# A change to a kernel

A Trainium2 kernel in Tile. Each change is traced through the code before it is run; then its result is given, and at the end why.

## The inputs

From the reference program:

~~~python
D_MODEL = 1024
BATCH = 1
SEQ = 2048
DEPTH = 1
CHUNK = 64
EPS = 1e-6
GDN_HEADS = 4
GDN_DK = 128
GDN_DV = 128
GDN_CONV = 4
GDN_QK = GDN_HEADS * GDN_DK
GDN_W = GDN_HEADS * GDN_DV
MLSTM_HEADS = 4
MLSTM_DH = 64
MLSTM_CONV = 4
MLSTM_W = MLSTM_HEADS * MLSTM_DH
S5_GROUPS = 16
S5_GROUP_CH = 16
S5_STATE = 64
S5_W = S5_GROUPS * S5_GROUP_CH
D_MIX = GDN_W + MLSTM_W + S5_W
D_FF = 2816
FFN_CONV = 3
IN_SPLITS = (GDN_QK, GDN_QK, GDN_W, GDN_W, GDN_HEADS, GDN_HEADS,
             MLSTM_W, MLSTM_W, MLSTM_W, MLSTM_W, MLSTM_HEADS, MLSTM_HEADS,
             S5_W)
D_IN = sum(IN_SPLITS)
kernel_name = 'hybrid_gdn_mlstm_s5_parallel_heads'
_first_inputs = setup_inputs
_narrow_inputs = setup_inputs
~~~

The reference program's inputs, by name, type and shape:

~~~text
x: float32 [1, 2048, 1024]
norm1_w: float32 [1, 1024]
w_in: float32 [1, 1024, 3344]
gdn_conv_w: float32 [1, 4, 1536]
gdn_a_log: float32 [1, 4]
gdn_dt_bias: float32 [1, 4]
gdn_norm_w: float32 [1, 128]
mlstm_conv_w: float32 [1, 4, 512]
mlstm_i_bias: float32 [1, 4]
mlstm_f_bias: float32 [1, 4]
mlstm_norm_w: float32 [1, 64]
s5_lam_re: float32 [1, 16, 64]
s5_lam_im: float32 [1, 16, 64]
s5_log_step: float32 [1, 16, 64]
s5_b_re: float32 [1, 16, 64, 16]
s5_b_im: float32 [1, 16, 64, 16]
s5_c_re: float32 [1, 16, 16, 64]
s5_c_im: float32 [1, 16, 16, 64]
s5_d: float32 [1, 256]
s5_w_glu: float32 [1, 256, 256]
w_out: float32 [1, 1024, 1024]
norm2_w: float32 [1, 1024]
w_up: float32 [1, 1024, 5632]
ffn_conv_w: float32 [1, 3, 5632]
ffn_conv_b: float32 [1, 5632]
w_down: float32 [1, 2816, 1024]
final_norm_w: float32 [1024]
~~~

## The kernel

This version passes the check below. Parts that the changes do not touch are left out, as marked.

~~~python
from contextlib import ExitStack
import concourse.bass as bass
import concourse.tile as tile
from concourse import mybir
from concourse._compat import with_exitstack
F32 = mybir.dt.float32
F32R = mybir.dt.float32r
I32 = mybir.dt.int32
AF = mybir.ActivationFunctionType
ALU = mybir.AluOpType
AX = mybir.AxisListType
SB = bass.MemoryType.SB
# ... lines 13 to 15 left out
L = 2048
DM = 1024
KD = DM // P
BT = 512
NB = L // BT
# ... lines 21 to 43 left out
        self.wr, self.rd, self.table, self.slots = {}, {}, None, {}
# ... lines 45 to 82 left out
        for k, (end, by) in log.get(name, {}).items():
# ... lines 84 to 153 left out
class Hybrid:
    def __init__(self, ctx, tc, ins, cst, out, dbg=None):
        self.ctx, self.tc, self.nc = ctx, tc, tc.nc
# ... lines 157 to 162 left out
    def pool(self, name, side=None, space=None, ctx=None):
        kw = {}
        if side is not None:
            kw["side"] = side
        if space is not None:
            kw["space"] = space
        else:
            kw["reuse_waits"] = "tile"
        p = (ctx or self.ctx).enter_context(self.tc.tile_pool(name=name, bufs=1, **kw))
        return Pool(self.clock, p, "ps" if space == PSUM else name)
# ... lines 173 to 194 left out
    def setup(self):
# ... lines 196 to 199 left out
        self.ps = self.pool("ps", space=PSUM, ctx=self.pctx)
        self.ident = cp.tile([P, P], F32, name="ident")
        S.dma_start(out=self.ident, in_=self.cst_d[C_ID])
    def params(self):
# ... lines 204 to 257 left out
        self.gr_d = [self.dram.tile([16, P], F32, name=f"gr{b}") for b in range(NB)]
        self.cr_d = [self.dram.tile([16, P], F32, name=f"cr{b}") for b in range(NB)]
# ... lines 260 to 283 left out
    def phase_a_pools(self):
        rt = "right"
        self.rctx, self.lctx = ExitStack(), ExitStack()
        self.hp = self.pool("hp", side=rt, ctx=self.rctx)
        self.wp = self.pool("wp", side=rt, ctx=self.rctx)
        self.cv = self.pool("cv", side=rt, ctx=self.rctx)
        self.x_pool()
        self.tp = self.pool("tp", ctx=self.lctx)
        self.gp = self.pool("gp", ctx=self.lctx)
# ... lines 293 to 295 left out
        self.w_order = [c for b in range(NB) for _, _, c in self.ops_a(b)]
        self.w_raw, self.w_rdy = [], []
        self.w_next = self.w_two = 0
        self.ones = self.tp.tile([P, P], F32, name="ones")
        self.V.memset(self.ones, 1.0)
        self.halo, self.hcon, self.htmp = [self.cv.tile([P, 16, 3], F32, name=nm) for nm in ("halo", "hcon", "htmp")]
        self.htap = self.cv.tile([P, 3, 16], F32, name="htap")
        self.Sst = [self.gp.tile([P, P], F32, tag=f"S{h}", bufs=2, name="S") for h in range(H)]
        for t in self.Sst:
            self.V.memset(t, 0.0)
    def x_pool(self):
        self.xctx = ExitStack()
        self.xp = self.pool("xp", side="right", ctx=self.xctx)
    def mlstm_pool(self):
        self.mp = self.pool("mp", ctx=self.lctx)
        self.Cst = self.mp.tile([P, 2, 65], F32, name="Cst")
        self.V.memset(self.Cst, 0.0)
        self.mst = self.mp.tile([P, 4], F32, name="mst", tag="mst", bufs=2)
        self.V.memset(self.mst, 0.0)
        self.ve = self.mp.tile([P, H, 65], F32, name="ve")
        self.V.memset(self.ve[:, :, 64:65], 1.0)
        self.qz = self.mp.tile([P, 2, 2, BT], F32, name="qz")
        self.G.memset(self.qz, 0.0)
    def w_load(self):
        if self.w_next >= len(self.w_order):
            return
        c = self.w_order[self.w_next]
        self.w_next += 1
        t = self.wp.tile([P, KD, P], F32, tag="wr", bufs=2, name="wr")
        if c is None:
            self.G.memset(t, 0.0)
            for j, c0 in enumerate((2048, 3080)):
                self.S.dma_start(out=t[:, :, 8 * j:8 * j + 8],
                                 in_=self.w_in[:, c0:c0 + 8].rearrange("(k p) c -> p k c", p=P))
        else:
            self.S.dma_start(out=t, in_=self.w_in[:, c:c + P].rearrange("(k p) c -> p k c", p=P))
        self.w_raw.append(t)
    def w_split(self):
        while self.w_raw:
            yield self.w_raw[0], lambda: len(self.w_rdy) + self.w_two < 2, "wh", "wl"
            w = self.w_raw.pop(0)
            hi = self.wp.tile([P, KD, P], F32R, tag="wh", bufs=3, name="wh")
            lo = self.wp.tile([P, KD, P], F32R, tag="wl", bufs=3, name="wl")
            self.split(hi, lo, w)
            self.w_rdy.append((hi, lo))
            self.w_load()
    def x_load(self, i):
        t = i % NCB
        if t == 0:
            self.X = self.xp.tile([P, NCB, DM], F32, tag="x", bufs=1, name="xt")
        self.S.dma_start(out=self.X[:, t, :], in_=self.ins["x"][0, i * P:(i + 1) * P, :])
        self.xq.append(self.X[:, t, :])
    def square_sums(self, xt, ss, junk):
        for j in range(2):
            self.A.activation(out=junk, in_=xt[:, j * 512:(j + 1) * 512], func=AF.Square, accum_out=ss[:, j:j + 1])
    def inv_rms(self, out, ss, t):
        V = self.V
        V.tensor_tensor(out=t, in0=ss[:, :, 0], in1=ss[:, :, 1], op=ALU.add)
        V.tensor_scalar(out=t, in0=t, scalar1=1.0 / DM, scalar2=EPS, op0=ALU.mult, op1=ALU.add)
        self.rsqrt(out, t, ss[:, :, 0])
    def x_first(self):
        ss = self.xp.tile([P, NCB, 2], F32, tag="ss", bufs=2, name="ss")
        rs = self.xp.tile([P, 2, NCB], F32, tag="rs", bufs=2, name="rs")
        for t in range(NCB):
            junk = self.xp.tile([P, 512], F32, tag="junk", bufs=1, name="junk")
            self.square_sums(self.xq[t], ss[:, t, :], junk)
            if t % 2:
                self.inv_rms(rs[:, 0, t - 1:t + 1], ss[:, t - 1:t + 1, :], rs[:, 1, t - 1:t + 1])
        for t, x in enumerate(self.xq):
            r = rs[:, 0, t:t + 1]
            if t < 2:
                self.A.activation(out=x, in_=x, func=AF.Copy, scale=r)
            else:
                self.V.tensor_scalar(out=x, in0=x, scalar1=r, scalar2=None, op0=ALU.mult)
        self.xdone = 0
# ... lines 371 to 377 stand in the diff
            junk = self.xp.tile([P, 512], F32, tag="junk", bufs=1, name="junk")
            self.square_sums(self.xq[tt], ss[:, tt, :], junk)
            yield self.xq[tt], 1.0
        self.inv_rms(rs[:, 0, :], ss, rs[:, 1, :])
        for tt in range(NCB):
            yield rs, 0.5
            xt = self.xq[tt]
            self.A.activation(out=xt, in_=xt, func=AF.Copy, scale=rs[:, 0, tt:tt + 1])
        for k in range(KD):
            yield self.xq[-1], "sd", 2.0
            ps = self.ps.tile([P, NCB, P], F32, tag="sd", bufs=3, name="psx")
            for j, x in enumerate(self.xq):
                self.T.transpose(out=ps[:, j, :], in_=x[:, k * P:(k + 1) * P], identity=self.ident)
            self.A.activation(out=self.X[:, :, k * P:(k + 1) * P], in_=ps, func=AF.Copy, scale=self.n1w[k])
        self.xdone = b
    def to_channels(self, xs, k, wcol, hi, lo, psum):
        ps = self.ps.tile([P, 4, P], F32, tag=psum[0], bufs=psum[1], name="psx")
        for j, x in enumerate(xs):
            self.T.transpose(out=ps[:, j, :], in_=x[:, k * P:(k + 1) * P], identity=self.ident)
        flat = ps.rearrange("p a b -> p (a b)")
        self.A.activation(out=hi, in_=flat, func=AF.Copy, scale=wcol)
        self.V.scalar_tensor_tensor(out=lo, in0=flat, scalar=wcol, in1=f32(hi), op0=ALU.mult, op1=ALU.subtract)
    def norm1(self, n, ps, w):
        hi, lo = self.h_tiles()
        self.hT = (hi, lo)
        prod = self.proj(ps, *w)
        for k in range(KD):
            yield "sd", lambda: self.drained >= min(n - 1 + k, n)
            self.to_channels(self.xq, k, self.n1w[k], hi[k], lo[k], ("sd", self.bufs["sd"]))
            if k > 1:
# ... lines 408 to 413 stand in the diff
    def h_tiles(self):
        return ([self.hp.tile([P, BT], F32R, tag=f"hh{k}", name="hh") for k in range(KD)],
                [self.hp.tile([P, BT], F32R, tag=f"hl{k}", name="hl") for k in range(KD)])
    def norm_next(self, b, n):
        hi, lo = [], []
        self.hN = (hi, lo)
        yield lambda: self.xdone >= b
        yield self.X
        for k in range(KD):
            yield lambda: self.kdone > k
            hi.append(self.hp.tile([P, BT], F32R, tag=f"hh{k}", name="hh"))
            lo.append(self.hp.tile([P, BT], F32R, tag=f"hl{k}", name="hl"))
            v = lambda t: t.rearrange("p (j t) -> p j t", j=NCB)
            x = self.X[:, :, k * P:(k + 1) * P]
# ... lines 428 to 436 stand in the diff
        for k in range(KD):
            yield lambda: len(lo) > k
            yield lo[k]
            self.mm(ps, (wh[:, k, :], wl[:, k, :], hi[k], lo[k]), k == 0, k == KD - 1)
    def last_two(self, b, n, ops, take, follow):
# ... lines 442 to 450 stand in the diff
            for p in pr:
                yield next(p[3])
            self.kdone = k + 1
        self.w_two = 0
        for kind, i, ps, g in pr:
            for _ in g:
                pass
            follow(kind, i, ps)
    def proj(self, ps, wh, wl):
        hi, lo = self.hT
        yield from self.mm3(ps, [(wh[:, k, :], wl[:, k, :], hi[k], lo[k]) for k in range(KD)])
    def post(self, steps):
        i = self.posts
        self.posts += 1
        yield lambda: self.posted >= i - 1
        yield from steps
        self.posted += 1
    def halo_sums(self):
        V = self.V
        if self.hblock == 1:
            for t in range(3):
                V.tensor_copy(out=self.htap[:, t, 0:12], in_=self.par[:, 16 + t * 12:28 + t * 12])
                V.tensor_copy(out=self.htap[:, t, 12:16], in_=self.par[:, 64 + t * 4:68 + t * 4])
        tap = lambda t, n: self.htap[:, t, :].unsqueeze(2).to_broadcast([P, 16, n])
        V.tensor_tensor(out=self.hcon, in0=self.halo, in1=tap(0, 3), op=ALU.mult)
        for t, n in ((1, 2), (2, 1)):
            V.tensor_tensor(out=self.htmp[:, :, 0:n], in0=self.halo[:, :, t:3], in1=tap(t, n), op=ALU.mult)
            V.tensor_tensor(out=self.hcon[:, :, 0:n], in0=self.hcon[:, :, 0:n], in1=self.htmp[:, :, 0:n], op=ALU.add)
    def conv4(self, b, ps, ci, taps, out):
        V, A = self.V, self.A
        yield "acc"
        if self.hblock < b:
            self.hblock = b
            self.halo_sums()
        acc = self.cv.tile([P, BT], F32, tag="acc", bufs=3, name="acc")
        A.activation(out=acc, in_=ps, func=AF.Copy, scale=taps[3])
        if b + 1 < NB:
            A.activation(out=self.halo[:, ci, :], in_=ps[:, BT - 3:BT], func=AF.Copy)
        yield acc
        for d in (1, 2, 3):
            V.scalar_tensor_tensor(out=acc[:, d:BT], in0=ps[:, 0:BT - d], scalar=taps[3 - d], in1=acc[:, d:BT],
                                   op0=ALU.mult, op1=ALU.add)
        if b:
            V.tensor_tensor(out=acc[:, 0:3], in0=acc[:, 0:3], in1=self.hcon[:, ci, :], op=ALU.add)
        self.drained += 1
        yield acc
        for o, sl in out:
            A.activation(out=o, in_=acc[sl, :], func=AF.Silu)
    def follow(self, b, kind, i, ps, st):
        A = self.A
        yield ps
        if kind in "qkv":
            t = self.tp.tile([P, BT], F32, tag="g" + kind, bufs=Q_BUFS if kind == "q" else 4, name="g" + kind)
            ci = 4 * "qkv".index(kind) + i
            yield from self.conv4(b, ps, ci, self.gcw[ci], [(t, slice(0, P))])
            st["tiles"][i].append(t)
            return
        if kind == "mq":
            yield from self.conv4(b, ps, 12 + i, self.mcw[i], [(self.qz[0:64, i, 0, :], slice(0, 64)),
                                                            (self.qz[64:128, i, 1, :], slice(64, 128))])
            return
        if kind == "mk":
            yield from self.conv4(b, ps, 14 + i, self.mcw[2 + i], [(st["mk"][:, i, :], slice(0, P))])
            return
        if kind in "gu":
            yield "acc"
            t = self.cv.tile([P, BT], F32, tag="acc", bufs=3, name="gu")
        if kind == "g":
            A.activation(out=t, in_=ps, func=AF.Copy)
            self.add_side(self.gates(b, t, st), True)
        elif kind == "u":
            us = t.rearrange("p (t n) -> p t n", t=8)
            A.activation(out=us, in_=ps.rearrange("p (n t) -> p t n", t=8), func=AF.Copy)
        elif kind == "z":
            t = self.tp.tile([P, BT], F32, tag="gz", bufs=Z_BUFS, name="gz")
            A.activation(out=t, in_=ps, func=AF.Silu)
            st["z"][i].append(t)
        elif kind == "mv":
            A.activation(out=st["mv"][:, i, :], in_=ps, func=AF.Copy)
        else:
            A.activation(out=st["mo"][:, i, :], in_=ps, func=AF.Sigmoid)
            if i == 1:
                self.ml_live.append(Side(self.mlstm(b, st["mk"], st["mv"], st["mo"], st)))
        self.drained += 1
        if kind == "g":
            yield lambda: "s" in st
        elif kind == "u":
            yield t
            self.S.dma_start(out=self.u_d[i * P:(i + 1) * P, :, b * 64:(b + 1) * 64], in_=us)
            if b == NB // 2 - 1 and i == 1:
                self.add_side(self.s5_part([(self.s5_run, (0, 128, 1))]))
            if b == NB - 1 and i == 1:
                self.xctx.close()
                self.add_side(self.s5_part([(self.s5_run, (128, 128, 4)), (self.s5_glu, ())]))
    @staticmethod
    def ops_a(b):
        qkv = [[(n, h, 512 * j + h * P) for j, n in enumerate("qkv")] for h in range(H)]
        z = [[("z", h, 1536 + h * P)] for h in range(H)]
        m = [(n, j, 2056 + 256 * i + j * P) for i, n in enumerate(("mq", "mk", "mv", "mo")) for j in range(2)]
        ops = [("g", 0, None), ("u", 0, 3088), ("u", 1, 3216)]
        unit = {"m": m}
        for h in range(H):
            unit.update({"0123"[h]: qkv[h], "abcd"[h]: z[h]})
        return sum((unit[c] for c in ORDER[b]), ops)
    def main_a(self):
        self.posts = self.posted = self.drained = self.hblock = n = 0
        for b in range(NB):
            st = {"tiles": [[] for _ in range(H)], "z": [[] for _ in range(H)]}
            def take(kind, i, n):
                if kind == "q":
                    yield lambda: len(self.gdn_live) < 4
# ... lines 562 to 568 stand in the diff
                yield lambda: self.w_rdy
                w = self.w_rdy.pop(0)
                if n == 0:
                    yield lambda: self.xdone >= b
                    yield tuple(self.xq)
                tag = f"b{n % 3}"
                yield w[1], tag, lambda: self.drained >= n - 2
                return w, self.ps.tile([P, BT], F32, tag=tag, bufs=1, name="ps" + kind)
            def follow(kind, i, ps):
                self.add_side(self.post(self.follow(b, kind, i, ps, st)))
                if kind == "v":
                    self.gdn_live.append(Side(self.gdn(b, i, st["tiles"][i], st["z"][i], st)))
            ops = [op[:2] for op in self.ops_a(b)]
            last = ops[-2:] if b < NB - 1 else []
            for kind, i in ops[:len(ops) - len(last)]:
                w, ps = yield from take(kind, i, n)
                if kind == "g":
                    yield from self.norm1(n, ps, w) if b == 0 else self.proj_next(ps, *w)
                else:
                    yield from self.proj(ps, *w)
                n += 1
                follow(kind, i, ps)
            if last:
                yield from self.last_two(b, n, last, take, follow)
                n += 2
    def decay(self):
        w = [self.const.tile([P, 4], F32, name=f"sw{i}") for i in range(3)]
        wi = self.const.tile([P, 4], I32, name="swi")
        self.exp(self.na, self.al, w[0], w[1], w[2], wi)
        self.V.tensor_scalar(out=self.na, in0=self.na, scalar1=-1.0, scalar2=None, op0=ALU.mult)
    def gates(self, b, gs, gt):
        V, A, S, T = self.V, self.A, self.S, self.T
        gp = self.tp
        yield gs, "sd"
        pt = self.ps.tile([P, NCB, P], F32, tag="sd", bufs=3, name="pt")
        for c in range(NCB):
            T.transpose(out=pt[:, c, :], in_=gs[:, c * P:(c + 1) * P], identity=self.ident)
        gt["s"] = True
        shp = [P, NCB, 16]
        tl = lambda nm, dt=F32, bufs=1, s=shp: gp.tile(s, dt, tag="G" + nm, bufs=bufs, name="G" + nm)
        y, ay, e, n, r, q, ii = tl("y"), tl("ay"), tl("e"), tl("n"), tl("r"), tl("q"), tl("ii", I32)
        bc = lambda a: a.unsqueeze(1).to_broadcast(shp)
        V.tensor_tensor(out=y, in0=pt[:, :, 0:16], in1=bc(self.gb), op=ALU.add)
        V.tensor_tensor(out=y, in0=y, in1=bc(self.sg), op=ALU.mult)
        V.scalar_tensor_tensor(out=ay, in0=y, scalar=-1.0, in1=y, op0=ALU.mult, op1=ALU.min)
        self.exp(e, ay, n, r, q, ii)
        if b == 0:
            self.decay()
        yield e
        V.tensor_scalar(out=n, in0=e, scalar1=2.0, scalar2=None, op0=ALU.add)
        V.reciprocal(out=n, in_=n)
        V.tensor_tensor(out=n, in0=n, in1=e, op=ALU.mult)
        V.tensor_tensor(out=r, in0=n, in1=n, op=ALU.mult)
        V.tensor_scalar(out=q, in0=r, scalar1=2.0 / 17, scalar2=None, op0=ALU.mult)
        for c in (15, 13, 11, 9, 7, 5, 3):
            V.scalar_tensor_tensor(out=q, in0=q, scalar=2.0 / c, in1=r, op0=ALU.add, op1=ALU.mult)
        V.scalar_tensor_tensor(out=q, in0=q, scalar=2.0, in1=n, op0=ALU.add, op1=ALU.mult)
        yield q
        V.scalar_tensor_tensor(out=q, in0=y, scalar=0.0, in1=q, op0=ALU.max, op1=ALU.add)
        beta = tl("beta", bufs=2, s=[P, H, NCB])
        yb = y[:, :, 0:4].rearrange("p c h -> p h c")
        eb = e[:, :, 0:4].rearrange("p c h -> p h c")
        t0 = tl("t0", s=[P, H, NCB])
        V.tensor_scalar(out=t0, in0=yb, scalar1=0.0, scalar2=None, op0=ALU.is_ge)
        V.scalar_tensor_tensor(out=beta, in0=eb, scalar=-1.0, in1=t0, op0=ALU.add, op1=ALU.mult)
        V.tensor_scalar(out=t0, in0=eb, scalar1=1.0, scalar2=None, op0=ALU.add)
        V.reciprocal(out=t0, in_=t0)
        V.scalar_tensor_tensor(out=beta, in0=beta, scalar=1.0, in1=t0, op0=ALU.add, op1=ALU.mult)
        gf = tl("gf", s=[P, 32])
        V.tensor_tensor(out=gf[:, 0:16].rearrange("p (h c) -> p h c", c=NCB),
                        in0=q[:, :, 4:8].rearrange("p c h -> p h c"),
                        in1=self.na.unsqueeze(2).to_broadcast([P, H, NCB]), op=ALU.mult)
        V.tensor_scalar(out=gf[:, 16:32].rearrange("p (c h) -> p c h", h=H), in0=q[:, :, 12:16],
                        scalar1=-1.0, scalar2=None, op0=ALU.mult)
# ... lines 643 to 677 left out
    def gdn(self, b, h, tiles, gz, gt):
# ... lines 679 to 688 left out
        side = lambda nm: self.ps.tile(sh, F32, tag="sd", bufs=3, name="sd_" + nm)
        hside = lambda nm: side(nm).rearrange("p c t -> p (c t)")[:, 0:256].rearrange("p (c t) -> p c t", c=NCB)
# ... lines 691 to 698 left out
        pk = side("k")
# ... lines 700 to 719 left out
        pq = side("q")
# ... lines 721 to 729 left out
        gk = side("gk")
# ... lines 731 to 748 left out
        gq = side("gq")
# ... lines 750 to 761 left out
        pv = side("v")
# ... lines 763 to 769 left out
        pt = side("pt")
# ... lines 771 to 774 left out
        for lev in range(1, NM):
# ... lines 776 to 795 left out
            pt = side("pt")
# ... lines 797 to 806 left out
        p1 = side("p1")
# ... lines 808 to 834 left out
        po = side("o")
# ... lines 836 to 853 left out
        pt = side("py")
# ... lines 855 to 861 left out
    def mlstm(self, b, kT, vT, og, gt):
# ... lines 863 to 972 left out
        self.ml_busy = False
        self.ml_done += 1
    def s5_setup(self, pool):
# ... lines 976 to 1102 left out
        S.dma_start(out=self.toep_d, in_=zero.unsqueeze(1).to_broadcast([P, NG, P]))
        x2 = tl("x2", s3)
        NQ = 4
        for q0 in range(0, NG, NQ):
            sl = slice(q0, q0 + NQ)
            bq = lambda x: x[:, sl].unsqueeze(2).to_broadcast([P, NQ, 16])
            qt = lambda nm, n: pool.tile([P, NQ, n, 16], F32, tag="t_" + nm, bufs=2, name="t_" + nm)
            CA, IT = qt("CA", 9), qt("IT", 8)
            yield {"V": LEAD, "G": LEAD}
            for k in range(9):
                todo = [(V, CA[:, :, k, :], C1, C2, x1)]
                if k < 8:
                    todo.append((G, IT[:, :, 7 - k, :], BB1, BB2, x2))
                for e, o, p1, p2, xx in todo:
                    e.tensor_tensor(out=o, in0=p1[:, sl], in1=bq(Ar[:, :, k]), op=M)
                    e.tensor_tensor(out=xx[:, sl], in0=p2[:, sl], in1=bq(Ai[:, :, k]), op=M)
                    e.tensor_tensor(out=o, in0=o, in1=xx[:, sl], op=AD)
                if k % 4 == 3:
                    yield {"V": LEAD, "G": LEAD}
            for g0 in range(0, NQ, 4):
                yield IT, CA, "sd"
                pi = self.ps.tile([P, 4, P], F32, tag="sd", bufs=3, name="pi")
                pk = self.ps.tile([P, 4, P], F32, tag="sd", bufs=3, name="pk")
                for g in range(g0, g0 + 4):
                    T.transpose(out=pi[:, g - g0, :], in_=IT[:, g].rearrange("p t h -> p (t h)"), identity=self.ident)
                for g in range(g0, g0 + 4):
                    T.matmul(out=pk[0:16, g - g0, :], lhsT=BB1[:, q0 + g, :],
                             rhs=CA[:, g, 0:8, :].rearrange("p m j -> p (m j)"), start=True, stop=True)
                A.activation(out=IT[:, g0:g0 + 4].rearrange("p g t h -> p g (t h)"), in_=pi, func=AF.Copy)
                KT = ctk("t_KT")
                A.activation(out=KT[0:16], in_=pk[0:16], func=AF.Copy)
                yield KT
                for t in range(8):
                    S.dma_start(out=self.toep_d[16 * t:16 * t + 16, q0 + g0:q0 + g0 + 4, 16 * t:P],
                                in_=KT[0:16, :, 0:P - 16 * t])
            S.dma_start(out=self.inj_d[:, sl, :], in_=IT.rearrange("p g t h -> p g (t h)"))
            S.dma_start(out=self.ca_d[:, sl, :], in_=CA[:, :, 1:9, :].rearrange("p g m j -> p g (m j)"))
        tt(self.r8, er, er, M)
        tt(self.r8, self.r8, self.r8, M)
        tt(self.r8, self.r8, self.r8, M)
        c0, s0 = cs, si
        for k in range(3):
            tt(a, c0, c0, M)
            tt(b_, s0, s0, M)
            tt(z, c0, s0, M)
            tt(self.c8, a, b_, SB)
            ts(self.s8, z, 2.0, M)
            c0, s0 = self.c8, self.s8
        ts(self.s8[64:128], self.s8[64:128], -1.0, M)
        rot = bcr.rearrange("p (g i e n) -> p g i e n", g=NG, i=2, e=2)
        base = [self.c8, self.s8]
        for i in range(2):
            C, Sn = rot[:, :, i, 0, :], rot[:, :, i, 1, :]
            V.memset(C[:, :, 0], 1.0)
            V.memset(Sn[:, :, 0], 0.0)
            V.tensor_copy(out=C[:, :, 1], in_=base[0])
            V.tensor_copy(out=Sn[:, :, 1], in_=base[1])
            k = 2
            while k <= 16:
                h = k // 2
                cm, sm = (a, b_) if k < 16 else (cr, ci)
                tt(cm, C[:, :, h], C[:, :, h], M)
                tt(z, Sn[:, :, h], Sn[:, :, h], M)
                tt(cm, cm, z, SB)
                tt(sm, C[:, :, h], Sn[:, :, h], M)
                ts(sm, sm, 2.0, M)
                if k < 16:
                    bk = lambda x: x.unsqueeze(2).to_broadcast([P, NG, k])
                    for o, a1, a2, op in ((C, cm, sm, SB), (Sn, sm, cm, AD)):
                        tt(x1[:, :, 0:k], C[:, :, 0:k], bk(a1), M)
                        tt(x2[:, :, 0:k], Sn[:, :, 0:k], bk(a2), M)
                        tt(o[:, :, k:2 * k], x1[:, :, 0:k], x2[:, :, 0:k], op)
                k *= 2
            base = [cr, ci]
# ... lines 1177 to 1189 stand in the diff
        more = n0 + N < L // 8
        W = N + 1 if more else N
        NI = -(-W // 16)
        tl = lambda nm, b=1, w=N: ep.tile([P, QG, w], F32, tag="e_" + nm, bufs=b, name="e_" + nm)
        chunks = lambda d, g: d[16 * g:16 * g + 16, :, n0:n0 + N].rearrange("h t n -> t h n")
        def table(nm, b, w, d, g0):
            t = tl(nm, b, w)
            S.dma_start(out=t, in_=d[:, g0:g0 + QG, :])
            return t
        def load(g0):
            U = tl("U", 2)
            for g in range(QG):
                S.dma_start(out=U[:, g, :], in_=chunks(self.u_d, g0 + g))
            return U, table("inj", 2, P, self.inj_d, g0), table("rot", 1, 64, self.rot_d, g0)
        yield 1.0
        nxt = load(0)
        for g0 in range(0, 16, QG):
            U, inj, rot = nxt
            toep, ca = table("toep", 1, P, self.toep_d, g0), table("ca", 1, P, self.ca_d, g0)
            yield rot, "e_X"
            Cr, Sr, x1, x2, Z, X = [tl(nm, 1, NI * 16) for nm in ("Cr", "Sr", "x1", "x2", "Z", "X")]
            i0 = n0 // 16
            sq = [P, NI, 16]
            for g in range(QG):
                v = lambda t: t[:, g, :].rearrange("p (i j) -> p i j", j=16)
                hi = [rot[:, g, 32 + 16 * e + i0:32 + 16 * e + i0 + NI].unsqueeze(2).to_broadcast(sq)
                      for e in range(2)]
                lo = [rot[:, g, 16 * e:16 + 16 * e].unsqueeze(1).to_broadcast(sq) for e in range(2)]
                for e, o, a1, a2, t1, t2, op in ((V, Cr, 0, 1, x1, x2, SB), (G, Sr, 1, 0, Z, X, AD)):
                    e.tensor_tensor(out=v(t1), in0=hi[0], in1=lo[a1], op=M)
                    e.tensor_tensor(out=v(t2), in0=hi[1], in1=lo[a2], op=M)
                    e.tensor_tensor(out=v(o), in0=v(t1), in1=v(t2), op=op)
            yield Cr, Sr, U, inj, "sd"
            if g0 + QG < 16:
                nxt = load(g0 + QG)
            pi = self.ps.tile([P, QG, N], F32, tag="sd", bufs=3, name="pi")
            for g in range(QG):
                T.matmul(out=pi[:, g, :], lhsT=inj[:, g, :], rhs=U[:, g, :], start=True, stop=True)
            sw = x2
            A.activation(out=sw[0:64, :, 0:N], in_=pi[64:128], func=AF.Copy)
            A.activation(out=sw[64:128, :, 0:N], in_=pi[0:64], func=AF.Copy)
            V.tensor_copy(out=Z[:, :, 0], in_=self.s5c[:, g0:g0 + QG])
            V.tensor_tensor(out=Z[:, :, 1:W], in0=pi[:, :, 0:W - 1], in1=Cr[:, :, 1:W], op=M)
            yield sw
            V.tensor_tensor(out=x1[:, :, 1:W], in0=sw[:, :, 0:W - 1], in1=Sr[:, :, 1:W], op=M)
            V.tensor_tensor(out=Z[:, :, 1:W], in0=Z[:, :, 1:W], in1=x1[:, :, 1:W], op=AD)
            for g in range(QG):
                V.tensor_tensor_scan(out=X[:, g, 0:W], data0=self.r8[:, g0 + g:g0 + g + 1].to_broadcast([P, W]),
                                     data1=Z[:, g, 0:W], initial=0.0, op0=M, op1=AD)
            if more:
                V.tensor_copy(out=self.s5c[:, g0:g0 + QG], in_=X[:, :, N])
            yield X
            Xn, Zn, xn = X[:, :, 0:N], Z[:, :, 0:N], x1[:, :, 0:N]
            A.activation(out=xn[0:64], in_=Xn[64:128], func=AF.Copy)
            A.activation(out=xn[64:128], in_=Xn[0:64], func=AF.Copy)
            V.tensor_tensor(out=Zn, in0=Xn, in1=Cr[:, :, 0:N], op=M)
            yield x1
            V.tensor_tensor(out=xn, in0=xn, in1=Sr[:, :, 0:N], op=M)
            V.tensor_tensor(out=Zn, in0=Zn, in1=xn, op=SB)
            yield Z, toep, ca, "sd"
            py = self.ps.tile([P, QG, N], F32, tag="sd", bufs=3, name="py")
            for g in range(QG):
                T.matmul(out=py[:, g, :], lhsT=toep[:, g, :], rhs=U[:, g, :], start=True, stop=False)
                T.matmul(out=py[:, g, :], lhsT=ca[:, g, :], rhs=Z[:, g, 0:N], start=False, stop=True)
            A.activation(out=Xn, in_=py, func=AF.Copy)
            yield X
            for g in range(QG):
                S.dma_start(out=chunks(self.ys_d, g0 + g), in_=X[:, g, 0:N])
    def s5_glu(self, ep):
        V, A, T, S = self.V, self.A, self.T, self.S
        NH = 128
        wg = ep.tile([P, 2, 256], F32, name="wg")
        S.dma_start(out=wg, in_=self.ins["s5_w_glu"][0].rearrange("(k p) c -> p k c", p=P))
        yield wg
# ... lines 1264 to 1294 left out
    def s5_part(self, parts):
        yield lambda: self.s5_ready and not self.s5_busy
        self.s5_busy = True
        for part, args in parts:
            c = ExitStack()
            yield from part(self.pool("s5e", ctx=c), *args)
            c.close()
# ... lines 1302 to 1339 left out
    def mixed(self):
        return self.y_done == NB * H and self.ml_done == NB and len(self.wout) == KD
    def ffn_pools(self):
        self.wctx.close()
        self.lctx.close()
        self.pctx.close()
        self.ps = self.pool("ps2", space=PSUM)
        self.bufs = {"big": 5, "sd": 3, "y": 1, "yh": 2, "yl": 2}
        self.bq = self.operands(self.pool("kp", ctx=self.rctx), 5)
        self.fw = self.pool("fw", ctx=self.rctx)
        self.op = self.pool("op", ctx=self.octx)
        self.ffn_plan()
        self.add_side(self.first_build())
    def out_proj(self):
# ... lines 1354 to 1367 left out
        def x_ahead():
            for i in range(n):
# ... lines 1370 to 1372 left out
                else:
                    if self.early < 0:
                        self.early = i
                        self.add_side(again(i))
# ... lines 1377 to 1380 left out
        def after(i, x, late, junk):
# ... lines 1382 to 1386 left out
            if late and i < n - 1:
# ... lines 1388 to 1391 left out
                yield from self.norm2(i, x, rs[:, 0:1])
            free.add(i)
        def again(e):
# ... lines 1395 to 1398 left out
            for i in range(e):
# ... lines 1400 to 1402 left out
                yield from self.norm2(i, x, rs[:, 0, i:i + 1])
        self.normed = set()
        self.add_side(y_ahead())
        self.add_side(x_ahead())
        for i in range(n):
# ... lines 1408 to 1413 left out
            x, late = yield from self.out_prod(xs, y)
            self.add_side(after(i, x, late, y[1].rearrange("p k t -> p (k t)")[:, 0:512]))
# ... lines 1416 to 1464 left out
    def first_build(self):
        yield lambda: all(i in self.normed for i in range(HALF // P))
        yield from self.build(0, lambda: self.op.tile([P, BT], F32, tag="n_b", bufs=4, name="n_b"))
# ... lines 1468 to 1511 left out
    def raw_load(self):
# ... lines 1513 to 1519 left out
        elif kind == "U":
# ... lines 1521 to 1530 left out
    def make(self):
# ... lines 1532 to 1553 left out
        elif j == 4:
# ... lines 1555 to 1572 left out
    def up_pair(self, hf, i):
# ... lines 1574 to 1577 left out
        def prod(o):
            ps = yield from self.bank()
# ... lines 1580 to 1582 left out
            yield from self.mm3(ps, [(hi[:, k, :], lo[:, k, :], bh[:, k, :], bl[:, k, :]) for k in range(4)])
# ... lines 1584 to 1618 left out
        ps = yield from prod(0)
# ... lines 1620 to 1622 left out
        ps = yield from prod(1)
# ... lines 1624 to 1626 left out
        ps = yield from prod(2)
# ... lines 1628 to 1630 left out
        ps = yield from prod(3)
# ... lines 1632 to 1635 left out
        ps = yield from prod(4)
# ... lines 1637 to 1641 left out
        ps = yield from prod(5)
# ... lines 1643 to 1646 left out
        ps = yield from prod(6)
# ... lines 1648 to 1651 left out
    def down(self, blk, dn, more):
# ... lines 1653 to 1700 left out
        for gi, ms in enumerate(groups):
# ... lines 1702 to 1708 left out
            for t in range(NT):
                tt = slice(t * P, (t + 1) * P)
                for c in range(2):
# ... lines 1712 to 1720 left out
                    if gi == len(groups) - 1:
# ... lines 1722 to 1724 left out
                        if c:
                            self.add_side(final(t))
# ... lines 1727 to 1734 left out
    def ffn(self):
        S = self.S
        self.fq = self.pool("fq", ctx=self.rctx)
# ... lines 1738 to 1743 left out
        for hf in range(NH):
            with ExitStack() as c:
                self.fu = self.pool("fu", side="right", ctx=c)
                while len(self.parts) < NPART - 1:
                    self.make()
                if hf == 0:
                    self.rest = False
                    self.add_side(self.rest_build(lambda: self.fu.tile([P, BT], F32, tag="f_cv", bufs=5, name="f_cv")))
                else:
                    yield lambda: self.built
                for i in range(MF):
                    if hf == 0 and i == 2:
                        self.add_side(self.last_norm())
                    yield from self.up_pair(hf, i)
                yield lambda: len(self.normed) == L // P
                for _, f in sorted(self.later, key=lambda x: x[0]):
                    f()
                self.later, self.fu = [], None
            with ExitStack() as c:
                dn = self.pool("dn", side="right", ctx=c)
                for nm, n, dt in (("x", 3, F32), ("h", 4, F32R), ("l", 4, F32R)):
                    dn.tile([P, BT], dt, tag="d_" + nm, bufs=n, name="d_" + nm)
                self.raw_mids = [], {}
                self.next_load = self.next_split = self.done_split = 0
                if hf + 1 < NH:
                    self.built = False
                    self.add_side(self.build(hf + 1, lambda: dn.tile([P, BT], F32, tag="d_a", bufs=8, name="d_b")))
                for q in range(NQ):
                    yield from self.down(hf * NQ + q, dn, q + 1 < NQ)
                yield lambda: not any(sd.gen.__name__ == "final" for sd in self.misc)
    def add_side(self, gen, first=False):
        self.misc.insert(0 if first else len(self.misc), Side(gen))
    def active(self):
        return self.misc + self.gdn_live[:3] + self.ml_live
    def ready(self, sd, now):
        t = 0.0
        for n in sd.needs:
            if callable(n):
                if not n():
                    return None
            elif isinstance(n, str):
                t = max(t, self.clock.slot(n, self.bufs[n]))
            elif isinstance(n, dict):
                t = max([t] + [self.clock.free[e] - v for e, v in n.items()])
            elif isinstance(n, float):
                t = max(t, sd.at + n)
            else:
                t = max(t, self.clock.written(n))
        return t
    def step(self, sd):
        self.cur = sd
        try:
            y = next(sd.gen)
        except StopIteration:
            for q in (self.gdn_live, self.ml_live, self.misc):
                if sd in q:
                    q.remove(sd)
            return False
        sd.needs = y if isinstance(y, tuple) else (y,)
        sd.at = max(self.now, self.clock.free["T"])
        return True
    def drive(self, main=None, cond=lambda: True):
        main = Side(main) if main else None
        while main or (self.active() and cond()):
            now = self.now = max(self.now, self.clock.free["T"])
            best, at = None, None
            for sd in self.active() + ([main] if main else []):
                r = self.ready(sd, now)
                if r is not None and (best is None or r < at):
                    best, at = sd, r
                    if r <= now:
                        break
            assert best, "nothing can go on"
            self.now = max(now, at)
            if not self.step(best) and best is main:
                return
    def finish_sides(self, cond=lambda: True):
        self.drive(None, cond)
    def run(self):
        self.now = 0.0
        self.bufs = {"b0": 1, "b1": 1, "b2": 1, "sd": 3, "sq0": 1, "sq1": 1, "e_X": 1, "acc": 3, "wh": 3, "wl": 3,
                     "y": 1, "yh": 2, "yl": 2}
        self.misc, self.gdn_live, self.ml_live = [], [], []
        self.inv_done = self.e_done = self.y_done = 0
        self.seq_done = [0, 0]
        self.ml_busy = self.s5_busy = self.s5_ready = False
        self.wout = []
        self.ml_done = self.glu_done = self.n_out = 0
        self.xq, self.xdone = [], -1
# ... lines 1833 to 1839 stand in the diff
        self.rctx.close()
        self.finish_sides(lambda: self.glu_done < 2 or self.s5_busy)
        self.rctx, c, self.wctx, self.octx = [ExitStack() for _ in range(4)]
        wo = self.pool("wo", side="right", ctx=c)
        self.oe = self.pool("oe", side="right", ctx=c)
        self.add_side(self.w_out_load(wo, self.pool("ws", side="right", ctx=self.wctx)))
        self.drive(self.out_proj())
        self.finish_sides()
        self.octx.close()
        c.close()
        self.bufs = {"big": 5, "sd": 3}
        self.drive(self.ffn())
        self.finish_sides()
@with_exitstack
def kernel_body(ctx: ExitStack, tc: tile.TileContext, *aps, dbg=None):
    names = _INS
    ins = dict(zip(names, aps[:len(names)]))
    cst, out = aps[len(names)], aps[len(names) + 1]
    k = Hybrid(ctx, tc, ins, cst, out, dbg)
    with tc.manual_schedule():
        k.run()
        if dbg:
            dbg(k)
        k.rctx.close()
_INS = ['x', 'norm1_w', 'w_in', 'gdn_conv_w', 'gdn_a_log', 'gdn_dt_bias', 'gdn_norm_w',
        'mlstm_conv_w', 'mlstm_i_bias', 'mlstm_f_bias', 'mlstm_norm_w',
        's5_lam_re', 's5_lam_im', 's5_log_step', 's5_b_re', 's5_b_im', 's5_c_re', 's5_c_im',
        's5_d', 's5_w_glu', 'w_out', 'norm2_w', 'w_up', 'ffn_conv_w', 'ffn_conv_b', 'w_down',
        'final_norm_w']
_OUTS = [((1, 2048, 1024), 'float32')]
def _constants():
    import numpy as np
    s, t = np.meshgrid(np.arange(P), np.arange(P), indexing="ij")
    c = np.zeros((C_N, P, P), np.float32)
    c[C_ID] = s == t
    c[C_TRI] = s <= t
    c[C_CAPT] = np.where(s <= t, 0.0, CAP)
    c[C_CAPD] = np.where(s > t, 0.0, CAP)
    c[C_MASK] = (s // 2 == t // 2) & (s > t)
    for i in range(1, NM):
        w = 1 << i
        up = [j for j in range(P) if (j // w) % 2 == 1]
        m = (s // (2 * w) == t // (2 * w)) & ((s // w) % 2 == 0)
        k = (i - 1) * 64
        c[C_UP + k // P, :, k % P:k % P + 64] = m[:, up]
    return c
def kernel(**inputs):
    import numpy as _np
    import concourse.bacc as _bacc
    import concourse.tile as _tile
    from concourse import mybir as _mybir
    from concourse.bass_utils import run_bass_kernel_spmd as _run
    nc = _bacc.Bacc("TRN2", target_bir_lowering=False, num_devices=1)
    arrays, args = {}, []
    for name in _INS + ["const"]:
        a = _constants() if name == "const" else _np.ascontiguousarray(inputs[name])
        arrays[f"in_{name}_dram"] = a
        args.append(nc.dram_tensor(f"in_{name}_dram", a.shape, _mybir.dt.from_np(a.dtype), kind="ExternalInput").ap())
    for i, (shape, dtype) in enumerate(_OUTS):
        dt = _mybir.dt.from_np(_np.dtype(dtype))
        args.append(nc.dram_tensor(f"out_{i}_dram", shape, dt, kind="ExternalOutput").ap())
    with _tile.TileContext(nc) as tc:
        kernel_body(tc, *args)
    r = _run(nc, [arrays], core_ids=[0])
    got = tuple(r.results[0][f"out_{i}_dram"] for i in range(len(_OUTS)))
    return got[0]
~~~

## The check

Each version is built for the chip and then run in the instruction-level simulator with its race detector on. The run must end, and the outputs must be finite and agree with the reference within bounds. A version can fail by a data race, a semaphore race, a deadlock, NaN or inf, wrong values, a read of memory that it has not written, or a refusal by the build. The simulator fills memory that was never written with NaN and refuses most reads of bytes that still belong to an earlier tile. Tile gives a tile its slot at its first write; tiles of one tag take their slots in the order in which the code first writes them, while other ready work may be reordered; a deadlock over slots is found when the kernel is built. The race detector takes semaphore waits and drains, with what follows from them, as order. Queue order serves between TensorE's matmuls and transposes, except in the row-tile case below; on another engine it does not order a compute instruction's write after an earlier compute instruction's read, whatever the distance. It also counts as data races, when nothing orders them, two engines on one PSUM bank and 32-partition quadrant, reads included; two matmuls from different row tiles of one tiling mode into one bank and quadrant; and two Pool instructions in which different Q7 cores both read or both write the same 16 partitions, the cores being counted from each operand's start partition. A wait on an engine's compute instruction covers its earlier compute instructions. Most reads of SBUF or PSUM bytes last written under another tensor's name are refused, padding included.

## Change 1, to the kernel above

~~~diff
--- before.py
+++ after.py
@@ -371,7 +371,7 @@
     def x_prep(self, b):
         for tt in range(NCB):
             self.x_load(b * NCB + tt)
-            yield 5.0 if b > 1 else 0.0
+            yield 5.0
         ss = self.xp.tile([P, NCB, 2], F32, tag="ss", bufs=2, name="ss")
         rs = self.xp.tile([P, 2, NCB], F32, tag="rs", bufs=2, name="rs")
         for tt in range(NCB):
@@ -408,6 +408,7 @@
                 yield lo[k - 2]
                 next(prod)
         self.xq = []
+        self.add_side(self.s5_first())
         self.add_side(self.x_prep(1))
         self.add_side(self.ffn_params())
         yield from prod
@@ -428,9 +429,7 @@
             self.A.activation(out=v(hi[k]), in_=x, func=AF.Copy)
             (self.V if k % 3 == 2 else self.G).tensor_tensor(out=v(lo[k]), in0=x, in1=f32(v(hi[k])), op=ALU.subtract)
         self.xq = []
-        if b == 1:
-            self.add_side(self.s5_first())
-        elif b < NB - 1:
+        if b < NB - 1:
             self.add_side(self.x_prep(b + 1))
     def proj_next(self, ps, wh, wl):
         hi, lo = self.hT = self.hN
@@ -442,9 +441,9 @@
         pr = []
         self.kdone = 0
         for j, (kind, i) in enumerate(ops):
+            self.w_two = j
             w, ps = yield from take(kind, i, n + j)
             pr.append((kind, i, ps, self.proj(ps, *w)))
-            self.w_two = j
             if j == 0:
                 self.add_side(self.norm_next(b + 1, n + 2), True)
         for k in range(KD):
@@ -562,7 +561,7 @@
                 if kind in "qz":
                     yield lambda: self.y_done > b * H + i - (Q_BUFS if kind == "q" else Z_BUFS)
                 if kind == "mq" and i == 0:
-                    yield lambda: not self.ml_busy
+                    yield lambda: self.s5_ready and not self.ml_busy
                     self.ml_busy = True
                     for nm in ("mk", "mv", "mo"):
                         st[nm] = self.mp.tile([P, 2, BT], F32, tag=nm, name=nm)
@@ -1177,13 +1176,11 @@
             yield {"V": LEAD}
         S.dma_start(out=self.rot_d, in_=rot.rearrange("p g i e n -> p g (i e n)"))
     def s5_first(self):
-        self.xctx.close()
         c = ExitStack()
-        yield from self.s5_setup(self.pool("s5s", side="right", ctx=c))
+        yield from self.s5_setup(self.pool("s5s", ctx=c))
         c.close()
+        self.mlstm_pool()
         self.s5_ready = True
-        self.x_pool()
-        yield from self.x_prep(2)
     def s5_run(self, ep, n0, N, QG):
         V, A, G, T, S = self.V, self.A, self.G, self.T, self.S
         M, AD, SB = ALU.mult, ALU.add, ALU.subtract
@@ -1833,7 +1830,6 @@
         self.setup()
         self.phase_a_pools()
         self.params()
-        self.mlstm_pool()
         self.add_side(self.w_split())
         self.drive(self.main_a())
         self.finish_sides(lambda: self.posted < self.posts)
~~~

### Trace

1. The hunks in order.
 - `x_prep`: the pause after each `x_load` becomes 5.0 for every block.
 - `norm1`: `s5_first` becomes a side before `x_prep(1)`, so it starts in block 0.
 - `norm_next`: after block b it adds `x_prep(b + 1)` for b = 1 and 2, and no longer `s5_first`.
 - `last_two`: `self.w_two = j` moves ahead of `take`; this concerns tags wh and wl, 3 slots each.
 - `take`: the first `mq` also waits for `s5_ready`.
 - `s5_first`: pool xp is no longer closed and reopened; s5s moves from the right side to the left; `mlstm_pool()` runs after `c.close()`.
 - `run`: `mlstm_pool()` is dropped from the start.

2. The pause. A float need gives `max(t, sd.at + n)`, a finite time. `drive` moves `now` forward to the best finite time, so 5.0 delays x_prep(1) and cannot block it. Closed.

3. The life of X. In block 0, `norm1` issues all eight `to_channels` calls, sets `self.xq = []`, then adds x_prep(1). Its first `x_load` makes a new tile of tag x (1 slot). All transposes reading the old X come earlier in the code, so the slot release needs nothing that is issued later.
 Middle trip: `norm_next(1, ..)` waits for `self.xdone >= 1`, reads X for k = 0 to 7, then adds x_prep(2), because 1 < 3. `norm_next(2, ..)` adds x_prep(3). `norm_next(3, ..)` adds nothing. Blocks 1, 2 and 3 are each loaded exactly once. The former route to x_prep(2) was the tail of `s5_first`; that line is removed, so no second load exists.

4. Closing xp. `self.xctx.close()` now occurs only in `follow` for u, i = 1, b = 3. By then block 3's `norm_next` has finished, because `proj_next` of block 3 waits for `len(lo) > k` up to k = 7 and the g operation precedes u. On the right side xp is the last pool opened (hp, wp, cv, xp), and s5s no longer stands there. Stack order holds.

5. Stack order on the left. The printed openings are tp, gp, s5s; then s5s closes, mp opens, and s5e comes later. Could s5e open between s5s and its close? `s5_part` starts with `yield lambda: self.s5_ready and not self.s5_busy`, and `s5_ready` is set after both `c.close()` and `mlstm_pool()`. So s5e always lies above mp, and it closes before `lctx`. Whether `ffn_params` opens a left pool is in left-out lines.

6. Space while s5s is open. The earlier layout held mp and s5s together with xp closed; the new one holds xp and s5s with mp not yet open. The question is whether xp takes more than mp gave back.
 Per partition, xp holds x 4·1024·4 = 16384, junk 2048, ss 2·32 and rs 2·32, about 18560 bytes, plus small padding.
 The printed part of mp alone is Cst 520, mst 2·16, ve 1040, qz 2·2·512·4 = 8192, and mk, mv, mo at 4096 each = 12288, together 22072 bytes, before anything in `mlstm`. If mp's tiles were reserved as they came, mk, mv and mo of block 0 were already made before the old `s5_first`, provided the m unit ran in block 0, which every block's `ops_a` needs for its `mq`.
 So s5s has at least as much room as before. Once mp is open, the set is tp, gp, mp, s5e with xp, which the old code also held after `self.x_pool()`. Closed by the sums.

7. Use of mp before it exists. `self.qz` is written in `follow` for mq, after `take` has waited for `s5_ready`. mk, mv and mo are made by `self.mp.tile` after that same wait. `mlstm` is made at mo, i = 1, later in the same unit. All of these follow `mlstm_pool()`.
 The `gates` side of block 0 may run before it. Its printed lines use no tile of mp; lines 643 to 677 are left out, so whether one of them names `self.mst` cannot be read.

8. Stale bytes under mp. Its tiles now lie where s5s tiles were. Cst, mst and qz are memset in full. ve is memset only at `[:, :, 64:65]`; columns 0 to 63 have to be written in `mlstm` before a read. That duty is not new: earlier those bytes were written by no mp instruction either, and memory never written holds NaN. The memsets on V and G over bytes that s5s DMAs may still read (the `rot_d` store) go through pools opened with `reuse_waits` = "tile", and Tile derives those waits from the accesses. `x_pool()` formerly reopened over s5s in the same way.

9. The wait on `s5_ready`: can it form a cycle? Main stops at mq in block 0. `s5_first` was added as a side in `norm1`, long before. Its printed needs are engine lead times, written tiles and the "sd" slots; none names main's progress. The sd tiles in `x_prep`, `to_channels` and `gates` are allocated, filled and read without a yield in between, so in code order they are released before the next allocation. `s5_setup` takes pi and pk after one sd wait and evacuates both before its next yield; two fit in three slots. gdn, w_split and x_prep(1) can meanwhile advance or rest. When s5_ready becomes True, main resumes. `ml_busy` is False at that time in block 0. No cycle.

10. `w_two`. With j = 0 the value is 0: one pair is held and at most two are ready, so 3 slots. With j = 1 it is now 1 before `take`. If `w_rdy` is empty, the test is 0 + 1 < 2, so `w_split` can still make the needed pair. If two were ready, the pop leaves two held and one ready, and 1 + 1 < 2 is false: total 3. In the old order, during the last yield of the second `take`, 1 + 0 < 2 allowed a fourth pair while both held pairs were still to be read. The new order closes that window. After the k loop `w_two = 0` is followed by `for _ in g` without a yield, and the next `w_split` comes after it.

11. Data for S5. The first `s5_part` is added in block 1 at u, i = 1, and reads u_d for 128 groups of 8 tokens = 1024 tokens, blocks 0 and 1, both stored earlier in code. The tables toep_d, inj_d, ca_d and rot_d are all written before `s5_ready`. DRAM dependences are Tile's, so the earlier setup only lengthens the distance. `s5_glu` and the second part are unaffected.

12. Engines and operands. No new instruction form appears; the memsets, DMAs and transposes are the old ones at another time. The Trainium skill's SBUF page says DMA and engine ports are separate, and VectorE and GpSimd contention only blocks, so running setup beside block 0 changes time and not values.

13. Weighing. Nothing printed leads to a fault. The riskiest new access is the first write to mp over the old s5s bytes and the later use of `self.qz`; the first is closed by the waits that Tile derives (step 8), the second by `yield lambda: self.s5_ready and not self.ml_busy`, with `mlstm_pool()` before `self.s5_ready = True`. What remains open is an unseen early use of `mst` in `gates` or an unseen left pool in `ffn_params`. The forecast is a pass.

Verdict before the run: it passes the check (chance of passing: 82 in 100).

### Result

The version passed the check.

## Why change 1 passed

A near version deadlocked:

~~~text
DeadlockException: Deadlock detected!
Tile wh_2901 (needed by I-2903, InstActivation from kernel.py::141) is waiting for a slot of tag 'wh' (without tag= or offset=, a tile's tag is its name) of pool 'wp' (bufs=3); all of that tag's slots are held by wh_2704, wh_2763, wh_2894.
Tile wr_2905 (needed by I-2906, InstDMACopy from kernel.py::141) is waiting for a slot of tag 'wr' (without tag= or offset=, a tile's tag is its name) of pool 'wp' (bufs=2); all of that tag's slots are held by wr_2767, wr_2898.
If the tiles on a line above must be live at the same time, raise bufs= for their tag or give some of them another tag.
  line 1897, in kernel: with _tile.TileContext(nc) as tc:
~~~

From that version to this one:

~~~diff
--- before.py
+++ after.py
@@ -442,7 +442,7 @@
         self.kdone = 0
         for j, (kind, i) in enumerate(ops):
+            self.w_two = j
             w, ps = yield from take(kind, i, n + j)
             pr.append((kind, i, ps, self.proj(ps, *w)))
-            self.w_two = j
             if j == 0:
                 self.add_side(self.norm_next(b + 1, n + 2), True)
~~~

The tightest place is tags `wh` and `wl`, three slots each, in `last_two`. There two weight pairs stay unread until the k loop issues their matmuls, while `w_split` keeps making more under `len(self.w_rdy) + self.w_two < 2`.

In the near version `self.w_two = j` stood after `take`. During the second `take`'s last yield, after its pop, w_two was still 0. With w_rdy empty, 0 + 0 < 2 makes a third pair, and 1 + 0 < 2 makes a fourth. The message matches: wh_2901 finds all slots held by wh_2704, wh_2763 and wh_2894, likely the two pairs of `pr` and one ready pair. wr_2905 is likely a consequence: its slot is held by wr_2767, which the stuck split still has to read.

With the line moved up, w_two is 1 in that window: 0 + 1 < 2 allows the third pair, 1 + 1 < 2 refuses the fourth. The slot rule comes from the message, the count from the code. Which queued work behind the stuck activation keeps the matmuls from freeing wh_2704 is not named by the message. The near version gave no program.

On a chip. No chip run of this version is shown, and a pass in the simulator leaves that open.

The trace in hindsight. The forecast was right. Step 10 decided it: it counted two held pairs plus one ready pair as 3 slots, and found that the old order allowed a fourth, which the near version's message bears out. Step 13 ranked another access as riskiest; the run that failed points to step 10's line instead. Steps 5 and 7 left open an unseen left pool in `ffn_params` and an early use of `mst` in `gates`; step 8 rested on left-out `mlstm` lines for columns 0 to 63 of ve. The pass settles the first two already when the kernel is built, the last in the simulator.

To carry over. When a counter limits how far a producer runs ahead, and the consumer is a generator, check its value at each yield between taking a buffer and updating the counter, and add held and ready buffers against the tag's slots.
